# Hybrid transformer layer with causal attention, gMLP branch and gated convolutional feed-forward

A Trainium2 kernel in Tile, and a series of changes to it. Each change is traced through the code, then its result is given.

The kernel runs one transformer layer over 1,024 tokens: a gMLP branch and an eight-head causal attention, a layer norm, a feed-forward block with short convolution and GELU, and a final gated stage. Matrix products split fp32 operands into a rounded high part and a remainder, and `mm3` adds three partial products in PSUM. Attention walks 32 units (query pair `I`, head `h`) in numbered slots: scores are issued ahead of their use, `due` and `later` hold deferred work, and `flush(3)` keeps the value products three slots behind the transposes. The feed-forward products use a seven-product block scheme in which `CHAIN` names the PSUM bank that accumulates each product and `OUT` or `DEST` the output block. Instructions are issued in code order under `tc.manual_schedule()`; tags such as `pg` (24 slots), `w` (12) and `raw` (2) share SBUF slots, and Tile adds the waits between engines.

## The inputs

The reference program's inputs, by name, type and shape:

~~~text
x: float32 [1, 1024, 1024]
p: float32 [1, 1, 1024, 256]
positions: int32 [1, 1024]
w_in: float32 [1, 1024, 2560]
ln_z_g: float32 [1, 512]
ln_z_b: float32 [1, 512]
w_s: float32 [1, 8, 128, 128]
b_s: float32 [1, 8, 128]
w_o: float32 [1, 1024, 1024]
ln1_g: float32 [1, 1024]
ln1_b: float32 [1, 1024]
w_ff_a: float32 [1, 1024, 2816]
w_ff_b: float32 [1, 1024, 2816]
conv_w: float32 [1, 3, 2816]
conv_b: float32 [1, 2816]
w_ff_down: float32 [1, 2816, 1024]
ln2_g: float32 [1, 1024]
ln2_b: float32 [1, 1024]
w_ple_gate: float32 [1, 1024, 1024]
b_ple_gate: float32 [1, 1024]
w_ple_in: float32 [1, 256, 1024]
ln3_g: float32 [1, 1024]
ln3_b: float32 [1, 1024]
~~~

## The kernel

This version passes the check below. Parts that the changes do not touch are left out, as marked.

~~~python
import collections
import math
from contextlib import ExitStack
import concourse.bass as bass
import concourse.tile as tile
from concourse import mybir
from concourse._compat import with_exitstack
import concourse._compat as _compat
def _warn_once_fixed(msg, *args, **kwargs):
    kwargs.pop("level", None)
    pass
_compat.warn_once_per_call_stack = _warn_once_fixed
_compat.log.warn_once_per_call_stack = _warn_once_fixed
try:
    import concourse.bass as _b
    _b.log.warn_once_per_call_stack = _warn_once_fixed
except Exception:
    pass
F32 = mybir.dt.float32
F32R = mybir.dt.float32r
I32 = mybir.dt.int32
AF = mybir.ActivationFunctionType
OP = mybir.AluOpType
PSUM = bass.MemoryType.PSUM
DRAM = bass.MemoryType.DRAM
S = 1024
DM = 1024
NT = S // 128
KB = DM // 128
H = 8
DH = 64
DFF = 2816
NF = DFF // 128
NG = NF // 2
DPLE = 256
ALPHA = 2.0 ** 0.25
EPS = 1e-5
NEG = -1e30
INV_FREQ = [1.0, 0.1939227432012558, 0.03760603070259094, 0.007292664609849453,
            0.0014142135623842478, 0.00027424818836152554, 5.3182957344688475e-05,
            1.0313385246263351e-05]
MAGIC = 12582912.0
TWO_PI = (6.28125, 0.0019350051879882812, 3.0199159819567e-07)
PI_CLAMP = 3.1415925
@with_exitstack
def hybrid_layer(ctx, tc, x, xT, pT, pos, w_in, ln_z_g, ln_z_b, w_sT, b_sT, w_o,
# ... lines 47 to 49 left out
    PE, ACT, DVE, POOL, SP = nc.tensor, nc.scalar, nc.vector, nc.gpsimd, nc.sync
    ctx.enter_context(tc.manual_schedule())
    consts = ctx.enter_context(tc.tile_pool(name="consts", bufs=1))
    pool = ctx.enter_context(tc.tile_pool(name="pool", bufs=1))
    small = ctx.enter_context(tc.tile_pool(name="small", bufs=2))
    dram = ctx.enter_context(tc.tile_pool(name="dram", bufs=1, space=DRAM))
    def big(shape, dt, name):
        return pool.tile(shape, dt, name=name, tag="L", bufs=3)
    def page(shape, dt, name):
        return pool.tile(shape, dt, name=name, tag="pg", bufs=24)
    def wpage(shape, dt, name):
        return pool.tile(shape, dt, name=name, tag="w", bufs=12)
    def rawpage(shape):
        return pool.tile(shape, F32, name="raw", tag="raw", bufs=2)
    psR = ctx.enter_context(tc.tile_pool(name="psR", bufs=1, space=PSUM, side="right"))
    psL, n_t, n_d = [], [0], [0]
    def psum_left(name):
        close_psum()
        cm = tc.tile_pool(name=name, bufs=2, space=PSUM)
        psL.extend([cm.__enter__(), cm])
    def close_psum():
        if psL:
            psL[1].__exit__(None, None, None)
            psL.clear()
    def ps1(tag):
        if tag == "T":
            tag = ("D1", "B", "B")[n_t[0] % 3]
            n_t[0] += 1
        if tag == "P":
            return psL[0].tile([128, 512], F32, name=tag, tag=tag, bufs=4)
        if tag in ("S", "O"):
            return psL[0].tile([128, 512], F32, name=tag, tag=tag, bufs=2)
        return psR.tile([128, 512], F32, name=tag, tag=tag, bufs=2 if tag == "B" else 1)
    def psA(name):
        return psL[0].tile([128, 1024], F32, name=name, tag="A", bufs=2)
    def psB(name):
        return ps1("B")
    def psD(name):
        n_d[0] += 1
        return ps1(f"D{(n_d[0] + 1) % 2}")
    def copy(eng, dst, src):
        if eng is ACT:
            ACT.activation(dst, src, AF.Copy)
        else:
            eng.tensor_copy(dst, src)
    def split(hi, lo, src, hi_eng=ACT, lo_eng=DVE):
        copy(hi_eng, hi, src)
        lo_eng.tensor_tensor(lo, src, hi.bitcast(F32), OP.subtract)
    def load_w(src, shape, name, hi_eng=ACT, lo_eng=POOL, parts=1, alloc=wpage):
# ... lines 99 to 104 left out
        for q in range(parts):
            sl = slice(q * n, (q + 1) * n)
            split(hi[:, sl], lo[:, sl], raw[:, sl], hi_eng, lo_eng)
        return hi, lo
    def mm3(ps, sh, sl, mh, ml, first, last, chain=False):
        PE.matmul(ps, sh, mh, start=first, stop=False, skip_group_check=chain)
        PE.matmul(ps, sh, ml, start=False, stop=False, skip_group_check=chain)
        PE.matmul(ps, sl, mh, start=False, stop=last, skip_group_check=chain)
    def bcast(dst, vec, n, eng=SP):
        eng.dma_start(dst, bass.AP(tensor=vec.tensor, offset=vec.offset, ap=[[0, 128], [1, n]]))
        return dst
    ctx.callback(close_psum)
    psum_left("psA1")
    ident = consts.tile([128, 128], F32, name="ident")
    mask = consts.tile([128, S], F32, name="mask")
    posi = consts.tile([128, NT], I32, name="posi")
    inv = consts.tile([128, 8], F32, name="inv")
    bs = consts.tile([128, H], F32, name="bs")
    cw = consts.tile([128, NF, 4], F32, name="cw")
    warm = wpage([128, 512], mybir.dt.bfloat16, "warm")
    DVE.memset(warm, 0.0)
    neghalf = consts.tile([128, 1], F32, name="neghalf")
    POOL.memset(neghalf, -0.5)
    negone = consts.tile([128, 2], F32, name="negone")
    POOL.memset(negone, -1.0)
    cos_t = consts.tile([128, NT, 8], F32, name="cos_t")
    sin_t = consts.tile([128, NT, 8], F32, name="sin_t")
    def ln_stats(src, n, eps=EPS):
        nch = n // 512
        st = small.tile([128, 2, 6], F32, name="st", bufs=2)
        for c in range(nch):
            DVE.bn_stats(st[:, c, :], src[:, c * 512:(c + 1) * 512])
        return ln_rs(st[:, 0:nch, :], eps)
    def ln_rs(st, eps):
        mv = small.tile([128, 2], F32, name="mv", bufs=3)
        DVE.bn_aggr(mv, st)
        rs = small.tile([128, 1], F32, name="rs", bufs=3)
        POOL.tensor_scalar(rs, mv[:, 1:2], eps, None, op0=OP.add)
        POOL.tensor_tensor(rs, rs, neghalf, OP.pow)
        return mv, rs
    def ln_dve(dst, src, mv, rs, g_bc, b_bc):
        DVE.scalar_tensor_tensor(dst, src, mv[:, 0:1], g_bc, op0=OP.subtract, op1=OP.mult)
        DVE.scalar_tensor_tensor(dst, dst, rs[:, 0:1], b_bc, op0=OP.mult, op1=OP.add)
    def ln_act_pool(dst, src, mv, rs, g_bc, b_bc):
        nb = small.tile([128, 1], F32, name="nb", bufs=2)
        DVE.scalar_tensor_tensor(nb, mv[:, 0:1], -1.0, rs, op0=OP.mult, op1=OP.mult)
        ACT.activation(dst, src, AF.Identity, bias=nb[:, 0:1], scale=rs[:, 0:1])
        POOL.tensor_tensor(dst, dst, g_bc, OP.mult)
        POOL.tensor_tensor(dst, dst, b_bc, OP.add)
    x1acc_d = dram.tile([NT, 128, DM], F32, name="x1acc_d")
    x1_d = dram.tile([NT, 128, DM], F32, name="x1_d")
    hid_d = dram.tile([NG, 128, 7, 512], F32, name="hid_d")
    xh = [[None] * 4 for _ in range(2)]
    xl = [[None] * 4 for _ in range(2)]
    def load_x(kh, tp, parts=1):
        raw = page([128, 4, 256], F32, "xraw")
        xh[kh][tp] = page([128, 4, 256], F32R, "xh")
        xl[kh][tp] = page([128, 4, 256], F32R, "xl")
        st = 4 // parts
        for k in range(0, 4, st):
            SP.dma_start(raw[:, k:k + st, :], xT[kh, tp, :, k:k + st, :])
        for k in range(0, 4, st):
            split(xh[kh][tp][:, k:k + st, :], xl[kh][tp][:, k:k + st, :], raw[:, k:k + st, :])
    def xs(a, k, i):
        return a[k // 4][i // 2][:, k % 4, (i % 2) * 128:(i % 2 + 1) * 128]
    class Loader:
        def __init__(self, srcs, shape, name, lo_eng=POOL):
            self.srcs, self.shape, self.name, self.lo_eng = srcs, shape, name, lo_eng
            self.done = []
        def load(self, n=1):
            for _ in range(n):
                self.done.append(load_w(self.srcs[len(self.done)], self.shape, self.name, lo_eng=self.lo_eng))
        def __getitem__(self, k):
            return self.done[k]
    def group(g, lo_eng=DVE):
        return Loader([w_in[g, s] for s in range(4)], [128, 2, 512], "wi", lo_eng)
    W = []
# ... lines 182 to 216 left out
    W = Wu
# ... lines 218 to 220 left out
    def z_norm(i, zz, stats):
        ln_dve(zz, zz, *stats, gbz[:, 0, :], gbz[:, 1, :])
        split(znh[:, i, :], znl[:, i, :], zz)
# ... lines 224 to 236 left out
    def dense_pair(j, W, pa):
        for k in range(KB):
            mh = W[k // 2][0][:, k % 2, :]
            ml = W[k // 2][1][:, k % 2, :]
            for t in range(2):
                i = 2 * j + t
                mm3(pa[:, t * 512:(t + 1) * 512], xs(xh, k, i), xs(xl, k, i), mh, ml, k == 0, k == KB - 1)
            yield
    def run(gen):
        for _ in gen:
            pass
    u = big([128, NT, 512], F32, "u")
    def gmlp(ch):
        for g in range(H):
            ps = (psB if g % 2 else psD)("gps")[:, 0:256]
# ... lines 252 to 258 left out
    def gm_T(i):
        gt = psB("gt")
        for k in range(4):
            PE.transpose(gt[:, k * 128:(k + 1) * 128], u[:, i, k * 128:(k + 1) * 128], ident)
        gm = page([128, 2, 512], F32R, "gm")
        split(gm[:, 0, :], gm[:, 1, :], gt)
        gms[i] = gm
    def wo_mm(ps, a, hf, WO):
        cs = slice(hf * 512, (hf + 1) * 512)
        for k in range(4):
            mm3(ps, a(0, k), a(1, k), WO[k][0][:, cs], WO[k][1][:, cs], k == 0, k == 3)
    WOL = Loader([w_o[4 + k] for k in range(4)], [128, 1024], "wol", DVE)
# ... lines 271 to 341 left out
    KE = big([128, 4, S], F32R, "KE")
    KO = big([128, 4, S], F32R, "KO")
    VL = big([128, 4, H, 128], F32R, "VL")
    VP = {}
    def vs(kb):
        if kb < 4:
            return VL[:, kb]
        if kb not in VP:
            VP[kb] = page([128, H, 128], F32R, "VP")
        return VP[kb]
    W = Wv
# ... lines 353 to 363 left out
    def rope(tok, j):
        tv = tok.rearrange("p a (h d) -> p a h d", h=H)
        cb = cos_t[:, 2 * j:2 * j + 2, None, :].to_broadcast([128, 2, H, 8])
        sb = sin_t[:, 2 * j:2 * j + 2, None, :].to_broadcast([128, 2, H, 8])
        r = page([128, 4, 2, H, 8], F32, "rt")
        x1 = tv[:, :, :, 0:8]
        x2 = tv[:, :, :, 8:16]
        POOL.tensor_tensor(r[:, 0], x1, cb, OP.mult)
        POOL.tensor_tensor(r[:, 1], x2, sb, OP.mult)
        POOL.tensor_tensor(r[:, 2], x2, cb, OP.mult)
        POOL.tensor_tensor(r[:, 3], x1, sb, OP.mult)
        POOL.tensor_tensor(x1, r[:, 0], r[:, 1], OP.subtract)
        POOL.tensor_tensor(x2, r[:, 2], r[:, 3], OP.add)
    def tok_T(tok, t, tag="B"):
        kt = ps1(tag)
        for k in range(4):
            PE.transpose(kt[:, k * 128:(k + 1) * 128], tok[:, t, k * 128:(k + 1) * 128], ident)
        return kt.rearrange("p (a b) -> p a b", a=4)
    def k_post(j, tok, t):
        kt = tok_T(tok, t)
        ts = slice((2 * j + t) * 128, (2 * j + t + 1) * 128)
        copy(ACT, KE[0:64, :, ts], kt[0:64])
        copy(ACT, KO[64:128, :, ts], kt[64:128])
        DVE.tensor_tensor(KE[64:128, :, ts], kt[0:64], KE[0:64, :, ts].bitcast(F32), OP.subtract)
        DVE.tensor_tensor(KO[0:64, :, ts], kt[64:128], KO[64:128, :, ts].bitcast(F32), OP.subtract)
    QE, QO, QL = {}, {}, {}
    def q_post(j, t):
        tok = q_toks[j]
        if t == 0:
            QE[j] = page([128, 4, 256], F32R, "qe")
            QO[j] = page([128, 4, 256], F32R, "qo")
            QL[j] = page([128, 4, 256], F32R, "ql")
        qe, qo, ql = QE[j], QO[j], QL[j]
        kt = tok_T(tok, t, "T")
        ts = slice(t * 128, (t + 1) * 128)
        copy(ACT, qe[0:64, :, ts], kt[0:64])
        copy(ACT, qo[64:128, :, ts], kt[64:128])
        copy(ACT, qo[0:64, :, ts], kt[64:128])
        def rest():
            copy(DVE, qe[64:128, :, ts], kt[0:64])
            DVE.tensor_tensor(ql[0:64, :, ts], kt[0:64], qe[0:64, :, ts].bitcast(F32), OP.subtract)
            DVE.tensor_tensor(ql[64:128, :, ts], kt[64:128], qo[64:128, :, ts].bitcast(F32), OP.subtract)
        return rest
    W = Wk
    Wq = group(0)
    post = None
    for j in range(4):
        pa = psA("kps")
        g = dense_pair(j, W, pa)
        if post is not None:
            for t in range(2):
                for _ in range(5 - 3 * t):
# ... lines 416 to 426 left out
    W = Wq
    q_toks = {}
    def q_dense(j):
        tok = page([128, 2, 512], F32, "tok")
        for t in range(2):
            ps = ps1("O") if j == 1 and t == 1 else ps1("D0")
            i = 2 * j + t
            for k in range(KB):
                mm3(ps, xs(xh, k, i), xs(xl, k, i), W[k // 2][0][:, k % 2, :], W[k // 2][1][:, k % 2, :],
                    k == 0, k == KB - 1)
                if k % 2 == 1 and k < KB - 1:
                    yield
            ACT.activation(tok[:, t, :], ps, AF.Copy, scale=0.125)
            yield
        rope(tok, j)
        q_toks[j] = tok
    pa = psA("qps")
    g = dense_pair(0, W, pa)
    for t in range(2):
        for _ in range(5 - 3 * t):
            next(g)
        k_post(*post, t)
    run(g)
    q_toks[0] = page([128, 2, 512], F32, "tok")
    ACT.activation(q_toks[0].rearrange("p a b -> p (a b)"), pa, AF.Copy, scale=0.125)
    rope(q_toks[0], 0)
    psum_left("psSO")
    WOU = []
    def load_wou():
        for k in range(4):
# ... lines 457 to 463 left out
            for hf in range(2):
                cs = slice(hf * 512, (hf + 1) * 512)
                copy(ACT, hi[:, cs], raw[:, cs])
                yield
                POOL.tensor_tensor(lo[:, cs], raw[:, cs], hi[:, cs].bitcast(F32), OP.subtract)
            if k == 0:
                yield
    unit_state = {}
    mixes = {}
    def unit_PV(I, h, m, pt):
        st = unit_state[I, h]
        if m == 0:
            st["o"] = ps1("O")
        o = st["o"]
        for kb in (2 * m, 2 * m + 1):
            full = kb <= 2 * I
            src = (kb - 2 * m) * 256
            osl = o[:, 0:256] if full else o[:, 128:256]
            wd = 256 if full else 128
            v = vs(kb)[:, h, :]
            for hl in range(2):
                PE.matmul(osl, v, pt[:, hl, src:src + wd], start=kb == 0 and hl == 0,
                          stop=kb == 2 * I + 1 and hl == 1)
    def unit_out(I, h):
        st = unit_state.pop((I, h))
        o = st["o"]
        p, odd = divmod(h, 2)
        if h == 0:
            mixes[I] = wpage([128, 4, 256], F32, "mixf")
        r, r2 = (slice(64, 128), slice(0, 64)) if odd else (slice(0, 64), slice(64, 128))
        ot = small.tile([128, 256], F32, name="ot", bufs=1)
        copy(ACT, ot[r], o[r2, 0:256])
        mix = mixes[I][r, p, :]
        later.append(lambda: DVE.tensor_tensor(mix, o[r, 0:256], ot[r], OP.add))
    x1 = {}
    lnp = []
    def ln1_gen(i, quick):
        xr = x1[i]
        st = small.tile([128, 2, 6], F32, name="st", bufs=2)
        for c in range(2):
            DVE.bn_stats(st[:, c, :], xr[:, c * 512:(c + 1) * 512])
            if not quick:
                yield
        mv = small.tile([128, 2], F32, name="mv", bufs=3)
        DVE.bn_aggr(mv, st)
        rs = small.tile([128, 1], F32, name="rs", bufs=3)
        POOL.tensor_scalar(rs, mv[:, 1:2], EPS, None, op0=OP.add)
        POOL.tensor_tensor(rs, rs, neghalf, OP.pow)
        if quick:
            ln_dve(xr, xr, mv, rs, *lnp)
            SP.dma_start(x1_d[i], xr)
            return
        yield
        nb = small.tile([128, 1], F32, name="nb", bufs=2)
        POOL.tensor_scalar(nb, mv[:, 0:1], rs[:, 0:1], -1.0, op0=OP.mult, op1=OP.mult)
        yield
        yield
        yield
        ACT.activation(xr, xr, AF.Identity, bias=nb[:, 0:1], scale=rs[:, 0:1])
        yield
        for par, op in ((lnp[0], OP.mult), (lnp[1], OP.add)):
            for hf in range(2):
                cs = slice(hf * 512, (hf + 1) * 512)
                POOL.tensor_tensor(xr[:, cs], xr[:, cs], par[:, cs], op)
                yield
                yield
        SP.dma_start(x1_d[i], xr)
    sides = []
    def advance():
        for g in list(sides):
            if next(g, "end") == "end":
                sides.remove(g)
    mix_hl = {}
    def mix_pages():
        return wpage([128, 4, 256], F32R, "mixh"), wpage([128, 4, 256], F32R, "mixl")
    def early_mix(I):
        mh, ml = mix_hl[I] = mix_pages()
        mf = mixes[I]
        copy(ACT, mh[:, 0:3], mf[:, 0:3])
        later.append(lambda: DVE.tensor_tensor(ml[:, 0:3], mf[:, 0:3], mh[:, 0:3].bitcast(F32), OP.subtract))
    def wo_up(I):
        if not lnp:
            lnp.append(bcast(page([128, DM], F32, "g1"), ln1_g, DM))
            lnp.append(bcast(page([128, DM], F32, "b1"), ln1_b, DM))
        mf = mixes.pop(I)
        mh, ml = mix_hl.pop(I, None) or mix_pages()
        for t in range(2):
            xr = x1[2 * I + t] = page([128, DM], F32, "x1")
            SP.dma_start(xr, x1acc_d[2 * I + t])
        for ps in ((slice(3, 4),) if I == 3 else (slice(0, 2), slice(2, 4))):
            copy(ACT, mh[:, ps], mf[:, ps])
            yield "stop"
            DVE.tensor_tensor(ml[:, ps], mf[:, ps], mh[:, ps].bitcast(F32), OP.subtract)
        if I < 3:
            yield "stop"
        for t in range(2):
            xr = x1[2 * I + t]
            ts = slice(t * 128, (t + 1) * 128)
            for hf in range(2):
                cs = slice(hf * 512, (hf + 1) * 512)
                ps = ps1("D1" if I == 3 and hf else "D0")
                for k in range(4):
                    mm3(ps, mh[:, k, ts], ml[:, k, ts], WOU[k][0][:, cs], WOU[k][1][:, cs], k == 0, k == 3)
                    if k < 3:
                        yield
                DVE.tensor_tensor(xr[:, cs], xr[:, cs], ps, OP.add)
                yield "stop"
            sides.append(ln1_gen(2 * I + t, I == 3))
    def s_chunks(I):
        out = []
        for part in range(2):
            n = (2 * I + part + 1) * 128
            out += [(part, c0, min(512, n - c0), c0 + 512 >= n) for c0 in range(0, n, 512)]
        return out
    def unit_S(I, h, chunk):
        part, c0, w_, last = chunk
        st = unit_state.setdefault((I, h), {})
        n = (2 * I + part + 1) * 128
        p, odd = divmod(h, 2)
        ts = slice(part * 128, (part + 1) * 128)
        q_hi = (QO if odd else QE)[I][:, p, ts]
        K = KO if odd else KE
        r = slice(64, 128) if odd else slice(0, 64)
        q_lo = QL[I][r, p, ts]
        if part == 0 and c0 == 0:
            st["den"] = small.tile([128, 2], F32, name="den", bufs=5)
            st["nmx"] = small.tile([128, 4], F32, name="nmx", bufs=5)
            st["sp"] = page([128, S], F32, "sp")
            st[0] = st["sp"][:, 0:n]
        elif part == 1 and c0 == 0:
            if I < 2:
                st[1] = st["sp"][:, n - 128:2 * n - 128]
            else:
                st["sp2"] = page([128, S], F32, "sp2")
                st[1] = st["sp2"][:, 0:n]
        if I == 0 and part == 1:
            o = st["ps"][:, 128:128 + w_]
        else:
            o = ps1("S")
            st["ps"] = o
            o = o[:, 0:w_]
        PE.matmul(o, q_hi, K[:, p, c0:c0 + w_], start=True, stop=False)
        PE.matmul(o, q_lo, K[r, p, c0:c0 + w_], start=False, stop=True)
        m0 = S - n + c0
        acc = st["nmx"][:, 2 * part + c0 // 512:2 * part + c0 // 512 + 1]
        prev = 3e38 if c0 == 0 else st["nmx"][:, 2 * part:2 * part + 1]
        if last:
            st["m", part] = acc
        dst = st[part][:, c0:c0 + w_]
        def ttr():
            DVE.tensor_tensor_reduce(dst, o, mask[:, m0:m0 + w_], op0=OP.add, op1=OP.min,
                                     accum_out=acc, scale=-1.0, scalar=prev)
        return ttr
    def unit_exp(I, h, part):
        st = unit_state[I, h]
        ACT.activation(st[part], st[part], AF.Exp, bias=st["m", part], scale=-1.0,
                       accum_out=st["den"][:, part:part + 1])
    def unit_norm(I, h):
        st = unit_state[I, h]
        rd = small.tile([128, 2], F32, name="rd", bufs=4)
        POOL.tensor_tensor(rd, st["den"], negone, OP.pow)
        for part in range(2):
            POOL.tensor_scalar(st[part], st[part], rd[:, part:part + 1], 1.0, op0=OP.mult, op1=OP.mult)
    def unit_T(I, h, m):
        st = unit_state[I, h]
        pp = ps1("T")
        blocks = [(0, 2 * m), (1, 2 * m)] + ([(0, 2 * m + 1)] if m < I else []) + [(1, 2 * m + 1)]
        for n, (part, kb) in enumerate(blocks):
            PE.transpose(pp[:, n * 128:(n + 1) * 128], st[part][:, kb * 128:(kb + 1) * 128], ident)
        w_ = len(blocks) * 128
        pt = page([128, 2, 512], F32R, "pt")
        copy(ACT, pt[:, 0, 0:w_], pp[:, 0:w_])
        later.append(lambda: DVE.tensor_tensor(pt[:, 1, 0:w_], pp[:, 0:w_], pt[:, 0, 0:w_].bitcast(F32),
                                               OP.subtract))
        return pt
    units = [(I, h) for I in range(4) for h in range(H)]
    pages_of = [1 if I < 2 else 2 for I, h in units]
    due = []
    later = []
    queue = []
    def pump(k):
        for _ in range(k):
            while queue:
                r = next(queue[0], "end")
                if r != "end":
                    break
                queue.pop(0)
            if queue and r == "stop":
                return
    def attention(plan):
        slot = 0
        s_ptr = 0
        pending = []
        outs = []
        def flush(keep):
            while len(pending) > keep:
                a = pending.pop(0)
                unit_PV(*a)
                if a[2] == a[0]:
                    outs.append(a[:2])
        for n in range(-3, len(units)):
            if n in plan:
                plan[n]()
            news = []
            v = s_ptr
            if v < len(units) and v - n <= 3 and sum(pages_of[max(n, 0):v + 1]) <= 6:
                news = [(v, ch) for ch in s_chunks(units[v][0])]
                s_ptr += 1
            banks = units[n][0] + 1 if n >= 0 else 1
            for m in range(banks):
                take = -(-len(news) // (banks - m))
                ttrs = [unit_S(*units[v], ch) for v, ch in news[:take]]
                for f in ttrs + later:
                    f()
                later.clear()
                for d in [d for d in due if d[0] <= slot]:
                    due.remove(d)
                    d[2]()
                for v, ch in news[:take]:
                    if ch[3]:
                        due.append((slot + 1, "e", lambda v=v, p=ch[0]: unit_exp(*units[v], p)))
                        if ch[0] == 1:
                            due.append((slot + 2, "n", lambda v=v: unit_norm(*units[v])))
                news = news[take:]
                if n >= 0:
                    I, h = units[n]
                    pt = unit_T(I, h, m)
                    pending.append((I, h, m, pt))
                    flush(3)
                if posts and slot >= posts[0][0] and posts[0][1] in q_toks:
                    later.append(q_post(*posts.pop(0)[1:]))
                pump(rate[0])
                for o in outs:
                    unit_out(*o)
                outs.clear()
                advance()
                slot += 1
        for f in later:
            f()
        later.clear()
        flush(0)
        for o in outs:
            unit_out(*o)
        for d in due:
            d[2]()
        for f in later:
            f()
    class XOp:
        def __init__(self, alloc):
            self.hl = alloc()
        def dst(self, hl, j):
            cs = slice(j * 128, (j + 1) * 128)
            if len(self.hl) == 1:
                return [(self.hl[0][:, hl, :, cs], slice(0, 4))]
            return [(self.hl[2 * hl + c][:, :, cs], slice(2 * c, 2 * c + 2)) for c in range(2)]
        def mov(self, hl, k):
            if len(self.hl) == 1:
                return self.hl[0][:, hl, k, :]
            return self.hl[2 * hl + k // 2][:, k % 2, :]
    def op_big():
        return [big([128, 2, 4, 512], F32R, "xop")]
    def op_pages(alloc):
        return lambda: [alloc([128, 2, 512], F32R, "xop") for _ in range(4)]
# ... lines 727 to 729 left out
    def t_pair(eng, j):
        e, o = x1[2 * j], x1[2 * j + 1]
        t = tc12[j] = page([128, DM], F32, "tc12")
        eng.tensor_tensor(t[:, 0:512], o[:, 0:512], e[:, 0:512], OP.subtract)
        eng.tensor_tensor(t[:, 512:1024], o[:, 512:1024], t[:, 0:512], OP.subtract)
    def t_pair2(eng, j):
        o = x1[2 * j + 1]
        t = tc34[j] = page([128, DM], F32, "tc34")
        eng.tensor_tensor(t[:, 0:512], o[:, 512:1024], o[:, 0:512], OP.subtract)
    def t_pair3(eng, j):
        e, t = x1[2 * j], tc34[j]
        eng.tensor_tensor(t[:, 512:1024], e[:, 512:1024], tc12[j][:, 512:1024], OP.subtract)
    def op_src(op, j):
        if op == "B11":
            return x1[2 * j][:, 0:512]
        if op == "B21":
            return x1[2 * j][:, 512:1024]
        if op == "B22":
            return x1[2 * j + 1][:, 512:1024]
        t = tc12 if op in ("T1", "T2") else tc34
        return t[j][:, 0:512] if op in ("T1", "T3") else t[j][:, 512:1024]
    def op_T(op, j, tag="B", defer=False):
        if op not in xops:
            xops[op] = XOp(op_alloc[op])
        ps = ps1(tag)
        src = op_src(op, j)
        for k in range(4):
            PE.transpose(ps[:, k * 128:(k + 1) * 128], src[:, k * 128:(k + 1) * 128], ident)
        pv = ps.rearrange("p (a b) -> p a b", a=4)
        his, los = xops[op].dst(0, j), xops[op].dst(1, j)
        for hi, sl in his:
            copy(ACT, hi, pv[:, sl])
        def sub():
            for (hi, sl), (lo, _) in zip(his, los):
                DVE.tensor_tensor(lo, pv[:, sl], hi.bitcast(F32), OP.subtract)
        if defer:
            later.append(sub)
        else:
            sub()
    def xt_gen():
        for j in range(2):
            for op in ("B11", "B21"):
                op_T(op, j, tag="S", defer=True)
                yield "stop"
# ... lines 774 to 789 left out
    def at_12():
        pump(20)
        sides.append(wou)
    def at_17():
        while next(wou, "end") != "end":
            pass
        rate[0] = 2
        queue.append(wo_up(0))
    def at_20():
        queue.append(wo_up(1))
    def at_25():
        rate[0] = 1
        queue.append(wo_up(2))
    attention({12: at_12, 17: at_17, 20: at_20, 25: at_25,
               30: lambda: queue.append(xt_gen()), 31: lambda: early_mix(3)})
    pump(100)
    raws = {}
    def load_raw(w, g, e):
        src = w_a if w == 0 else w_b
        r = rawpage([128, DM]) if e == 0 else wpage([128, DM], F32, "wraw")
        SP.dma_start(r, src[2 * g + e])
        raws[w, e] = r
    SEQ = ("A11", "A12", "S2", "S1", "S3", "S4", "A22")
    XOPS = ("B11", "B21", "T2", "T1", "T3", "B22", "T4")
    wops, s24 = {}, {}
    LO, HI = slice(0, 512), slice(512, 1024)
    def prep_s(w, eng):
        r0, r1 = raws[w, 0], raws[w, 1]
        t = s24[w] = page([128, DM], F32, "s24")
        eng.tensor_tensor(r0[:, LO], r0[:, LO], r1[:, LO], OP.subtract)
        eng.tensor_tensor(t[:, LO], r1[:, HI], r0[:, LO], OP.subtract)
    def prep(q, alloc=None, eng=POOL):
        if q >= NG * 14:
            return
        g, r = divmod(q, 14)
        p, w = divmod(r, 2)
        op = SEQ[p]
        alloc = alloc or wpage
        r0, r1 = raws[w, 0], raws.get((w, 1))
        if op == "S2":
            if g:
                prep_s(w, DVE)
            t = s24[w]
            DVE.tensor_tensor(t[:, HI], r0[:, HI], t[:, LO], OP.subtract)
            DVE.tensor_tensor(r1[:, LO], r1[:, LO], r1[:, HI], OP.add)
        src = {"A11": (r0, LO), "A12": (r0, HI), "S2": (s24.get(w), LO), "S3": (r0, LO), "A22": (r1, HI),
               "S1": (r1, LO), "S4": (s24.get(w), HI)}[op]
        t = alloc([128, 2, 4, 128], F32R, "wop")
        split(t[:, 0].rearrange("p a b -> p (a b)"), t[:, 1].rearrange("p a b -> p (a b)"), src[0][:, src[1]],
              ACT, eng)
        wops[q] = t
        if op == "S3" and g + 1 < NG:
            load_raw(w, g + 1, 0)
        if op == "A22" and g + 1 < NG:
            load_raw(w, g + 1, 1)
    banks, ctile, tt = {}, {}, {}
    CHAIN = "XYXZXZX"
    OUT = ((0, 0), (0, 0), (0, 1), (1, 1), (1, 1), (0, 1), (1, 0))
    def eo(t, e):
        return t.rearrange("p (j e c) -> p e j c", e=2, c=128)[:, e]
    def blk(t):
        return t.rearrange("p (j c) -> p j c", c=128)
    def product(q, cs=slice(0, 512)):
        g, r = divmod(q, 14)
        p, w = divmod(r, 2)
        c = CHAIN[p]
        if p in (0, 1, 3) and cs.start == 0:
            banks[c, w] = ps1("P" if c == "X" else ("D0", "D1")[w] if c == "Z" or g == 0 else "B")
        bank = banks[c, w]
        t, x = wops[q], xops[XOPS[p]]
        if cs.stop == 512:
            del wops[q]
        for k in range(4):
            mm3(bank[:, cs], t[:, 0, k, :], t[:, 1, k, :], x.mov(0, k)[:, cs], x.mov(1, k)[:, cs],
                k == 0 and p in (0, 1, 3) and cs.start == 0, k == 3, True)
    def evac(q):
        g, r = divmod(q, 14)
        p, w = divmod(r, 2)
        if p == 0:
            ctile[g, w, 0] = page([128, S], F32, "ct")
        if p == 3:
            ctile[g, w, 1] = page([128, S], F32, "ct")
        e, o = OUT[p]
        dst = eo(ctile[g, w, e], o)
        bank = blk(banks[CHAIN[p], w])
        if p in (0, 2, 3, 6):
            copy(ACT, dst, bank)
        else:
            DVE.tensor_tensor(dst, dst, bank, OP.add)
    def conv1(g, e):
        f = 2 * g + e
        c = ctile.pop((g, 0, e))
        t = tt[g, e] = page([128, S], F32, "ht")
        ACT.activation(t, c, AF.Identity, bias=cw[:, f, 3:4], scale=cw[:, f, 2:3])
        DVE.scalar_tensor_tensor(t[:, 1:S], c[:, 0:S - 1], cw[:, f, 1:2], t[:, 1:S], op0=OP.mult, op1=OP.add)
        DVE.scalar_tensor_tensor(t[:, 2:S], c[:, 0:S - 2], cw[:, f, 0:1], t[:, 2:S], op0=OP.mult, op1=OP.add)
    def conv2(g, e):
        ACT.activation(tt[g, e], tt[g, e], AF.Gelu)
    def conv3(g, e):
        POOL.tensor_tensor(tt[g, e], tt[g, e], ctile[g, 1, e], OP.mult)
    def hid_out(g):
# ... lines 891 to 894 left out
        DVE.tensor_tensor(blk(c1[:, LO]), eo(t1, 0), blk(c0[:, HI]), OP.subtract)
        DVE.tensor_tensor(blk(c1[:, HI]), eo(t0, 1), eo(t1, 1), OP.add)
        hv = hid_d[g].rearrange("p o (j c) -> p o j c", c=128)
        SP.dma_start(hv[:, 0], eo(t0, 0))
        SP.dma_start(hv[:, 1], eo(t1, 0))
        SP.dma_start(hv[:, 2], eo(t1, 1))
        SP.dma_start(hid_d[g][:, 3:5, :], c0.rearrange("p (a b) -> p a b", a=2))
        SP.dma_start(hid_d[g][:, 5:7, :], c1.rearrange("p (a b) -> p a b", a=2))
    HIDX = {"A11": 0, "A12": 1, "A22": 2, "S3": 3, "S2": 4, "S4": 5, "S1": 6}
    n = 0
    for r in wo_up(3):
# ... lines 906 to 911 left out
        if n in (8, 10):
            op_T("B11" if n == 8 else "B21", 2)
        if n in (7, 8, 10, 11):
            prep(n - 7 if n < 9 else n - 8, page, DVE if n < 9 else POOL)
        if n in (7, 9):
            load_raw(n // 9, 0, 1)
        if n in (1, 3):
            t_pair2(DVE, n // 3)
        if n in (9, 12):
            op_T("T2", n // 12)
        advance()
    psum_left("psP")
    prep_s(0, POOL)
    for q in range(4):
        product(q, slice(0, 256))
        if q == 0:
            op_T("B11", 3)
            while sides:
                advance()
            t_pair(DVE, 3)
            prep_s(1, POOL)
        if q == 1:
            op_T("B21", 3)
        if q == 2:
            op_T("T2", 2)
    DSEQ = ("A11", "A12", "S2", "S1", "S3", "S4", "A22")
    wd0, wd1 = [], []
    aops, bops, araw = {}, {}, {}
    def load_wd0(q):
        wd0.append(big([128, 4, DM], F32, "wd0"))
        for g in range(4 * q, min(4 * q + 4, NG)):
            SP.dma_start(wd0[q][:, g % 4, LO], w_down[2 * g, :, LO])
    def load_wd1(n):
        for g in range(len(wd1), min(len(wd1) + n, NG)):
            wd1.append(page([128, DM], F32, "wd1"))
            SP.dma_start(wd1[g][:, LO], w_down[2 * g + 1, :, LO])
    def load_wd_rest(n):
        for _ in range(min(n, len(rest))):
            g = rest.pop(0)
            SP.dma_start(wd0[g // 4][:, g % 4, HI], w_down[2 * g, :, HI])
            SP.dma_start(wd1[g][:, HI], w_down[2 * g + 1, :, HI])
    rest = list(range(NG))
    def load_x1(n):
        for i in order[len(x1r):len(x1r) + n]:
            x1r.append(i)
            x1[i] = page([128, DM], F32, "x1r")
            SP.dma_start(x1[i], x1_d[i])
    x1r = []
    order = [0, 2, 4, 6, 1, 3, 5, 7]
    starts = [(p, g) for p in range(7) for g in range(0, NG, 2)]
    def fetch():
        if not starts:
            return
        p, g = starts.pop(0)
        m = min(2, NG - g)
        r = rawpage([128, 2, 512])
        SP.dma_start(r[:, 0:m, :], hid_d[g:g + m].rearrange("g p o n -> p g o n")[:, :, HIDX[DSEQ[p]], :])
        for c in range(m):
            araw[p * NG + g + c] = r
    def add_down(n):
        for first, f in ((12, 0), (18, 1), (23, 2), (29, 3)):
# ... lines 973 to 979 left out
            elif f == 1:
                DVE.tensor_tensor(b11, b12, b11, OP.add)
            elif f == 2:
                DVE.tensor_tensor(b21, b21, b11, OP.subtract)
            else:
                DVE.tensor_tensor(b11, b22, b11, OP.subtract)
    def prep_down(n):
        if n >= 7 * NG:
            return
        p, g = divmod(n, NG)
        ra = araw.pop(n)[:, g % 2, :]
        A = aops[n] = wpage([128, 2, 512], F32R, "aop")
        split(A[:, 0], A[:, 1], ra)
        if g % 2 or g == NG - 1:
            fetch()
        w0 = wd0[g // 4][:, g % 4, :]
        if p in (0, 2, 3):
            src = w0[:, LO]
        elif p == 4:
            src = w0[:, HI]
        else:
            src = wd1[g][:, HI if p == 5 else LO]
        B = bops[n] = wpage([128, 2, 512], F32R, "bop")
        split(B[:, 0], B[:, 1], src)
    swap = {2: lambda: load_wd0(0), 3: lambda: (fetch(), fetch()), 4: lambda: load_wd0(1),
            6: lambda: load_wd0(2), 9: lambda: load_wd1(2), 11: lambda: prep_down(0), 12: lambda: load_wd1(2),
            13: lambda: prep_down(1)}
    first = {1: "T2 3", 2: "B22 0", 3: "T1 0 T1 1", 4: "T1 2 T1 3", 5: "T3 0 T3 1", 6: "T3 2 T3 3",
             7: "B22 1 B22 2", 8: "B22 3", 9: "T4 0 T4 1", 10: "T4 2 T4 3"}
    todo = collections.defaultdict(list)
    LOOK = 5
    for q in range(NG * 14):
        if q >= 14 * (NG - 1) and q % 14 in swap:
            swap[q % 14]()
        product(q, slice(256, 512) if q < 4 else slice(0, 512))
        if q > 0:
            evac(q - 1)
# ... lines 1017 to 1019 left out
        if 0 < q < 5:
            t_pair3(POOL, q - 1)
        a = first.get(q, "").split()
        for op, j in zip(a[::2], a[1::2]):
            op_T(op, int(j))
        for f, *a in todo.pop(q, ()):
            f(*a)
        if q + LOOK >= 4:
# ... lines 1028 to 1030 left out
        if q % 14 == 0:
            g = q // 14
            for d, f, e in ((12, conv1, 0), (13, conv2, 0), (14, conv3, 0), (14, conv1, 1), (15, conv2, 1),
                            (16, conv3, 1), (18, hid_out, None)):
                todo[q + d].append((f, g) if e is None else (f, g, e))
    DEST = [(0, 0), (0, 0), (0, 1), (1, 1), (1, 1), (0, 1), (1, 0)]
    dbank = {}
    touched = set()
    evq = []
    def evac_down(e, hf, j, bank):
        d = x1[2 * j + e][:, HI if hf else LO]
        if (e, hf, j) in touched:
            DVE.tensor_tensor(d, d, bank, OP.add)
        else:
            touched.add((e, hf, j))
            DVE.scalar_tensor_tensor(d, d, ALPHA, bank, op0=OP.mult, op1=OP.add)
    def drain(k):
        for _ in range(min(k, len(evq))):
            evac_down(*evq.pop(0))
    def down_product(p, hook=None):
        c = CHAIN[p]
        if p in (0, 1, 3):
            dbank[c] = [ps1(t) for t in (("P",) * 4 if p == 0 else ("B", "B", "D0", "D1"))]
        bank = dbank[c]
        for g in range(NG):
            n = p * NG + g
            A, B = aops.pop(n), bops.pop(n)
            for j in range(4):
                cs = slice(j * 128, (j + 1) * 128)
                mm3(bank[j], A[:, 0, cs], A[:, 1, cs], B[:, 0], B[:, 1], g == 0 and p in (0, 1, 3), g == NG - 1, True)
            if n == 0:
                evac(14 * NG - 1)
            for f, *a in todo.pop(14 * NG + n, ()):
                f(*a)
            add_down(n)
            prep_down(n + 2)
            if p == 0:
                load_wd1(1)
            if 7 <= n < 11 or 21 <= n < 25:
                load_x1(1)
            if 9 <= n:
                load_wd_rest(1)
            if n != NG:
                drain(2)
            if hook:
                hook(g)
        evq.extend((*DEST[p], j, bank[j]) for j in range(4))
    for p in range(5):
        down_product(p)
    wg, graw = {}, {}
    wgh, wgl0 = [None, None], []
    def load_gate(k):
        graw[k] = page([128, DM], F32, "graw")
        SP.dma_start(graw[k], w_gate[k])
    def split_gate(k):
        if wgh[k // 4] is None:
            wgh[k // 4] = big([128, 4, DM], F32R, "wgh")
        if k == 0:
# ... lines 1089 to 1094 left out
    def load_ple(k):
        plraw.append(page([128, DM], F32, "plraw"))
        SP.dma_start(plraw[-1], w_ple[k] if k < 2 else pT[k - 2])
    def split_ple():
        hi, lo = page([128, DM], F32R, "plh"), page([128, DM], F32R, "pll")
        split(hi, lo, plraw.pop(0), ACT, POOL if len(pl) % 2 else DVE)
        pl.append((hi, lo))
    g2 = bcast(page([128, DM], F32, "g2"), ln2_g, DM, SP)
    b2 = bcast(page([128, DM], F32, "b2"), ln2_b, DM, SP)
    x2T = {}
    def x2_T(i, split_banks=False):
        x2h = page([128, KB, 128], F32R, "x2h")
        x2l = page([128, KB, 128], F32R, "x2l")
# ... lines 1108 to 1121 left out
    def gate(i, nxt, mid):
# ... lines 1123 to 1127 left out
        st = small.tile([128, 3, 6], F32, name="st3", bufs=1)
# ... lines 1129 to 1161 left out
    def ln2(i):
        mv, rs = ln_stats(x1[i], DM)
        return lambda: ln_dve(x1[i], x1[i], mv, rs, g2, b2)
    rests = []
    def hook5(g):
        for k, a, b in ((4, 1, 3), (5, 2, 4), (6, 3, 5), (7, 4, 6), (0, 6, 8), (1, 7, 9), (2, 8, 10), (3, 9, 11)):
            if g == a:
                load_gate(k)
            if g == b:
                split_gate(k)
# ... lines 1172 to 1197 left out
def kernel(**inputs):
# ... lines 1199 to 1239 left out
    for name, v in lay.items():
        v = np.ascontiguousarray(v)
        arrays[f"in_{name}_dram"] = v
        args[name] = nc.dram_tensor(f"in_{name}_dram", v.shape, mybir.dt.from_np(v.dtype),
                                    kind="ExternalInput").ap()
    args["out"] = nc.dram_tensor("out_0_dram", (S, DM), F32, kind="ExternalOutput").ap()
# ... lines 1246 to 1250 left out
~~~

## The check

Each version is built for the chip and then run in the instruction-level simulator with its race detector on. The run must end, and the outputs must be finite and agree with the reference within bounds. A version can fail by a data race (a PSUM bank conflict among them), a semaphore race, a deadlock, NaN or inf, wrong values, a read of memory that it has not written, or a refusal by the build. The simulator fills memory that was never written with NaN and refuses most reads of bytes that still belong to an earlier tile. Tile gives a tile its slot at its first write; tiles of one tag take their slots in the order in which the code first writes them, while other ready work may be reordered; a deadlock over slots is found when the kernel is built.

## Change 1, to the kernel above

~~~diff
--- before.py
+++ after.py
@@ -827,8 +827,7 @@
         alloc = alloc or wpage
         r0, r1 = raws[w, 0], raws.get((w, 1))
         if op == "S2":
-            if g:
-                prep_s(w, DVE)
+            prep_s(w, DVE)
             t = s24[w]
             DVE.tensor_tensor(t[:, HI], r0[:, HI], t[:, LO], OP.subtract)
             DVE.tensor_tensor(r1[:, LO], r1[:, LO], r1[:, HI], OP.add)
@@ -921,7 +920,6 @@
             op_T("T2", n // 12)
         advance()
     psum_left("psP")
-    prep_s(0, POOL)
     for q in range(4):
         product(q, slice(0, 256))
         if q == 0:
@@ -929,7 +927,6 @@
             while sides:
                 advance()
             t_pair(DVE, 3)
-            prep_s(1, POOL)
         if q == 1:
             op_T("B21", 3)
         if q == 2:
~~~

The change drops the two early `prep_s` calls on `POOL` and has `prep` run `prep_s(w, DVE)` at every `S2`, the first group included. Two things are to be checked: whether the `s24` pages, now first written later in the order of tag `pg`, get slots without a circular wait, and whether `r0[:, LO]` is still unmodified when `A11` is split and reduced exactly once before `S2`.

`prep_s` takes its page from tag `pg`, 24 slots, at `eng.tensor_tensor(t[:, LO], r1[:, HI], r0[:, LO], OP.subtract)`; the last reader is the `S4` split. Only the start moves, in group 0, to a later point, so those two `s24` pages are held for less of the program. The printed page that passes ahead is the `tc12` page of `t_pair(DVE, 3)`, on DVE in front of `S2`. The old `DVE.tensor_tensor(t[:, HI], r0[:, HI], t[:, LO], OP.subtract)` already waited for the `POOL` write, so nothing behind it on DVE's in-order queue freed that slot. The new first write stands just ahead of that same line on that queue, and closes no circle.

`A11` is `q` = 0 and 1, split by `prep` at `n` = 7 and 8. `S2` is `q` = 4 and 5, and `prep_s` now has that one call site: one call per `w` and group. Its in-place subtract follows the `A11` reads, and it reads `r1[:, LO]` before the `OP.add` line changes it. `S3` then splits a value reduced once.

Verdict: it passes the check.

Result: the version passed the check.

## Change 2, to the kernel above

This one passes the check and is taken as given; a later change starts from it.

~~~diff
--- before.py
+++ after.py
@@ -469,6 +469,7 @@
             if k == 0:
                 yield
     unit_state = {}
+    dens, rds, rbs = {}, {}, {}
     mixes = {}
     def unit_PV(I, h, m, pt):
         st = unit_state[I, h]
~~~

## Change 3, on top of change 2

This one passes the check and is taken as given; some later changes start from it.

~~~diff
--- before.py
+++ after.py
@@ -125,7 +125,7 @@
     DVE.memset(warm, 0.0)
     neghalf = consts.tile([128, 1], F32, name="neghalf")
     POOL.memset(neghalf, -0.5)
-    negone = consts.tile([128, 2], F32, name="negone")
+    negone = consts.tile([128, 4], F32, name="negone")
     POOL.memset(negone, -1.0)
     cos_t = consts.tile([128, NT, 8], F32, name="cos_t")
     sin_t = consts.tile([128, NT, 8], F32, name="sin_t")
@@ -386,14 +386,15 @@
         copy(ACT, KO[64:128, :, ts], kt[64:128])
         DVE.tensor_tensor(KE[64:128, :, ts], kt[0:64], KE[0:64, :, ts].bitcast(F32), OP.subtract)
         DVE.tensor_tensor(KO[0:64, :, ts], kt[64:128], KO[64:128, :, ts].bitcast(F32), OP.subtract)
-    QE, QO, QL = {}, {}, {}
+    QE, QO, QLE, QLO = {}, {}, {}, {}
     def q_post(j, t):
         tok = q_toks[j]
         if t == 0:
             QE[j] = page([128, 4, 256], F32R, "qe")
             QO[j] = page([128, 4, 256], F32R, "qo")
-            QL[j] = page([128, 4, 256], F32R, "ql")
-        qe, qo, ql = QE[j], QO[j], QL[j]
+            QLE[j] = page([128, 4, 256], F32R, "qle")
+            QLO[j] = page([128, 4, 256], F32R, "qlo")
+        qe, qo, qle, qlo = QE[j], QO[j], QLE[j], QLO[j]
         kt = tok_T(tok, t, "T")
         ts = slice(t * 128, (t + 1) * 128)
         copy(ACT, qe[0:64, :, ts], kt[0:64])
@@ -401,8 +402,10 @@
         copy(ACT, qo[0:64, :, ts], kt[64:128])
         def rest():
             copy(DVE, qe[64:128, :, ts], kt[0:64])
-            DVE.tensor_tensor(ql[0:64, :, ts], kt[0:64], qe[0:64, :, ts].bitcast(F32), OP.subtract)
-            DVE.tensor_tensor(ql[64:128, :, ts], kt[64:128], qo[64:128, :, ts].bitcast(F32), OP.subtract)
+            DVE.tensor_tensor(qle[0:64, :, ts], kt[0:64], qe[0:64, :, ts].bitcast(F32), OP.subtract)
+            DVE.tensor_tensor(qlo[64:128, :, ts], kt[64:128], qo[64:128, :, ts].bitcast(F32), OP.subtract)
+            copy(POOL, qle[64:128, :, ts], qle[0:64, :, ts].bitcast(F32))
+            copy(POOL, qlo[0:64, :, ts], qlo[64:128, :, ts].bitcast(F32))
         return rest
     W = Wk
     Wq = group(0)
@@ -476,6 +479,10 @@
         if m == 0:
             st["o"] = ps1("O")
         o = st["o"]
+        if m == 0 and h % 2:
+            rb = rbs.pop((I, h // 2))
+            for part in range(2):
+                PE.transpose(o[:, 256 + part * 128:384 + part * 128], rb[:, part, :], ident)
         for kb in (2 * m, 2 * m + 1):
             full = kb <= 2 * I
             src = (kb - 2 * m) * 256
@@ -485,6 +492,10 @@
             for hl in range(2):
                 PE.matmul(osl, v, pt[:, hl, src:src + wd], start=kb == 0 and hl == 0,
                           stop=kb == 2 * I + 1 and hl == 1)
+        if m == I and h % 2 == 0:
+            rb = rbs[I, h // 2] = small.tile([128, 2, 128], F32, name="rb", bufs=1)
+            copy(POOL, rb.rearrange("p a (b c) -> p a b c", c=64),
+                 rds.pop((I, h // 2))[:, :, :, None].to_broadcast([128, 2, 2, 64]))
     def unit_out(I, h):
         st = unit_state.pop((I, h))
         o = st["o"]
@@ -492,10 +503,12 @@
         if h == 0:
             mixes[I] = wpage([128, 4, 256], F32, "mixf")
         r, r2 = (slice(64, 128), slice(0, 64)) if odd else (slice(0, 64), slice(64, 128))
-        ot = small.tile([128, 256], F32, name="ot", bufs=1)
-        copy(ACT, ot[r], o[r2, 0:256])
         mix = mixes[I][r, p, :]
-        later.append(lambda: DVE.tensor_tensor(mix, o[r, 0:256], ot[r], OP.add))
+        copy(ACT, mix, o[r2, 0:256])
+        later.append(lambda: DVE.tensor_tensor(mix, o[r, 0:256], mix, OP.add))
+        if odd:
+            both = mixes[I][:, p, :]
+            later.append(lambda: DVE.tensor_tensor(both, both, o[:, 256:512], OP.mult))
     x1 = {}
     lnp = []
     def ln1_gen(i, quick):
@@ -584,10 +597,11 @@
         ts = slice(part * 128, (part + 1) * 128)
         q_hi = (QO if odd else QE)[I][:, p, ts]
         K = KO if odd else KE
-        r = slice(64, 128) if odd else slice(0, 64)
-        q_lo = QL[I][r, p, ts]
+        q_lo = (QLO if odd else QLE)[I][:, p, ts]
         if part == 0 and c0 == 0:
-            st["den"] = small.tile([128, 2], F32, name="den", bufs=5)
+            if not odd:
+                dens[I, p] = small.tile([128, 2, 2], F32, name="den", bufs=4)
+            st["den"] = dens[I, p]
             st["nmx"] = small.tile([128, 4], F32, name="nmx", bufs=5)
             st["sp"] = page([128, S], F32, "sp")
             st[0] = st["sp"][:, 0:n]
@@ -604,7 +618,7 @@
             st["ps"] = o
             o = o[:, 0:w_]
         PE.matmul(o, q_hi, K[:, p, c0:c0 + w_], start=True, stop=False)
-        PE.matmul(o, q_lo, K[r, p, c0:c0 + w_], start=False, stop=True)
+        PE.matmul(o, q_lo, K[:, p, c0:c0 + w_], start=False, stop=True)
         m0 = S - n + c0
         acc = st["nmx"][:, 2 * part + c0 // 512:2 * part + c0 // 512 + 1]
         prev = 3e38 if c0 == 0 else st["nmx"][:, 2 * part:2 * part + 1]
@@ -618,13 +632,11 @@
     def unit_exp(I, h, part):
         st = unit_state[I, h]
         ACT.activation(st[part], st[part], AF.Exp, bias=st["m", part], scale=-1.0,
-                       accum_out=st["den"][:, part:part + 1])
-    def unit_norm(I, h):
-        st = unit_state[I, h]
-        rd = small.tile([128, 2], F32, name="rd", bufs=4)
-        POOL.tensor_tensor(rd, st["den"], negone, OP.pow)
-        for part in range(2):
-            POOL.tensor_scalar(st[part], st[part], rd[:, part:part + 1], 1.0, op0=OP.mult, op1=OP.mult)
+                       accum_out=st["den"][:, part, h % 2:h % 2 + 1])
+        if part == 1 and h % 2:
+            rd = rds[I, h // 2] = small.tile([128, 2, 2], F32, name="rd", bufs=5)
+            POOL.tensor_tensor(rd.rearrange("p a b -> p (a b)"),
+                               dens.pop((I, h // 2)).rearrange("p a b -> p (a b)"), negone, OP.pow)
     def unit_T(I, h, m):
         st = unit_state[I, h]
         pp = ps1("T")
@@ -683,8 +695,6 @@
                 for v, ch in news[:take]:
                     if ch[3]:
                         due.append((slot + 1, "e", lambda v=v, p=ch[0]: unit_exp(*units[v], p)))
-                        if ch[0] == 1:
-                            due.append((slot + 2, "n", lambda v=v: unit_norm(*units[v])))
                 news = news[take:]
                 if n >= 0:
                     I, h = units[n]
~~~

## Change 4, on top of change 3

~~~diff
--- before.py
+++ after.py
@@ -387,13 +387,20 @@
         DVE.tensor_tensor(KE[64:128, :, ts], kt[0:64], KE[0:64, :, ts].bitcast(F32), OP.subtract)
         DVE.tensor_tensor(KO[0:64, :, ts], kt[64:128], KO[64:128, :, ts].bitcast(F32), OP.subtract)
     QE, QO, QLE, QLO = {}, {}, {}, {}
+    q_lows = []
+    def zero_q_lows():
+        e, o = page([128, 4, 256], F32R, "qle"), page([128, 4, 256], F32R, "qlo")
+        POOL.memset(e[64:128].bitcast(F32), 0.0)
+        POOL.memset(o[0:64].bitcast(F32), 0.0)
+        q_lows.append((e, o))
     def q_post(j, t):
         tok = q_toks[j]
         if t == 0:
             QE[j] = page([128, 4, 256], F32R, "qe")
             QO[j] = page([128, 4, 256], F32R, "qo")
-            QLE[j] = page([128, 4, 256], F32R, "qle")
-            QLO[j] = page([128, 4, 256], F32R, "qlo")
+            if j:
+                zero_q_lows()
+            QLE[j], QLO[j] = q_lows.pop()
         qe, qo, qle, qlo = QE[j], QO[j], QLE[j], QLO[j]
         kt = tok_T(tok, t, "T")
         ts = slice(t * 128, (t + 1) * 128)
@@ -404,8 +411,6 @@
             copy(DVE, qe[64:128, :, ts], kt[0:64])
             DVE.tensor_tensor(qle[0:64, :, ts], kt[0:64], qe[0:64, :, ts].bitcast(F32), OP.subtract)
             DVE.tensor_tensor(qlo[64:128, :, ts], kt[64:128], qo[64:128, :, ts].bitcast(F32), OP.subtract)
-            copy(POOL, qle[64:128, :, ts], qle[0:64, :, ts].bitcast(F32))
-            copy(POOL, qlo[0:64, :, ts], qlo[64:128, :, ts].bitcast(F32))
         return rest
     W = Wk
     Wq = group(0)
@@ -450,6 +455,7 @@
             next(g)
         k_post(*post, t)
     run(g)
+    zero_q_lows()
     q_toks[0] = page([128, 2, 512], F32, "tok")
     ACT.activation(q_toks[0].rearrange("p a b -> p (a b)"), pa, AF.Copy, scale=0.125)
     rope(q_toks[0], 0)
@@ -494,7 +500,7 @@
                           stop=kb == 2 * I + 1 and hl == 1)
         if m == I and h % 2 == 0:
             rb = rbs[I, h // 2] = small.tile([128, 2, 128], F32, name="rb", bufs=1)
-            copy(POOL, rb.rearrange("p a (b c) -> p a b c", c=64),
+            copy(ACT, rb.rearrange("p a (b c) -> p a b c", c=64),
                  rds.pop((I, h // 2))[:, :, :, None].to_broadcast([128, 2, 2, 64]))
     def unit_out(I, h):
         st = unit_state.pop((I, h))
@@ -584,13 +590,18 @@
                 yield "stop"
             sides.append(ln1_gen(2 * I + t, I == 3))
     def s_chunks(I):
+        if I == 0:
+            return [[(0, 0, 128, True, 0), (1, 0, 256, True, 128)]]
+        if I == 2:
+            return [[(0, 0, 512, False, 0)], [(1, 0, 512, False, 0)],
+                    [(0, 512, 128, True, 0), (1, 512, 256, True, 128)]]
         out = []
         for part in range(2):
             n = (2 * I + part + 1) * 128
-            out += [(part, c0, min(512, n - c0), c0 + 512 >= n) for c0 in range(0, n, 512)]
+            out += [[(part, c0, min(512, n - c0), c0 + 512 >= n, 0)] for c0 in range(0, n, 512)]
         return out
     def unit_S(I, h, chunk):
-        part, c0, w_, last = chunk
+        part, c0, w_, last, off = chunk
         st = unit_state.setdefault((I, h), {})
         n = (2 * I + part + 1) * 128
         p, odd = divmod(h, 2)
@@ -611,12 +622,9 @@
             else:
                 st["sp2"] = page([128, S], F32, "sp2")
                 st[1] = st["sp2"][:, 0:n]
-        if I == 0 and part == 1:
-            o = st["ps"][:, 128:128 + w_]
-        else:
-            o = ps1("S")
-            st["ps"] = o
-            o = o[:, 0:w_]
+        if off == 0:
+            st["ps"] = ps1("S")
+        o = st["ps"][:, off:off + w_]
         PE.matmul(o, q_hi, K[:, p, c0:c0 + w_], start=True, stop=False)
         PE.matmul(o, q_lo, K[:, p, c0:c0 + w_], start=False, stop=True)
         m0 = S - n + c0
@@ -685,17 +693,17 @@
             banks = units[n][0] + 1 if n >= 0 else 1
             for m in range(banks):
                 take = -(-len(news) // (banks - m))
-                ttrs = [unit_S(*units[v], ch) for v, ch in news[:take]]
+                news, now = news[take:], [(v, ch) for v, chs in news[:take] for ch in chs]
+                ttrs = [unit_S(*units[v], ch) for v, ch in now]
                 for f in ttrs + later:
                     f()
                 later.clear()
                 for d in [d for d in due if d[0] <= slot]:
                     due.remove(d)
                     d[2]()
-                for v, ch in news[:take]:
+                for v, ch in now:
                     if ch[3]:
                         due.append((slot + 1, "e", lambda v=v, p=ch[0]: unit_exp(*units[v], p)))
-                news = news[take:]
                 if n >= 0:
                     I, h = units[n]
                     pt = unit_T(I, h, m)
@@ -838,8 +846,7 @@
         alloc = alloc or wpage
         r0, r1 = raws[w, 0], raws.get((w, 1))
         if op == "S2":
-            if g:
-                prep_s(w, DVE)
+            prep_s(w, DVE)
             t = s24[w]
             DVE.tensor_tensor(t[:, HI], r0[:, HI], t[:, LO], OP.subtract)
             DVE.tensor_tensor(r1[:, LO], r1[:, LO], r1[:, HI], OP.add)
@@ -932,7 +939,6 @@
             op_T("T2", n // 12)
         advance()
     psum_left("psP")
-    prep_s(0, POOL)
     for q in range(4):
         product(q, slice(0, 256))
         if q == 0:
~~~

The change zeroes the unused halves of `qle` and `qlo`, copies `rb` on `ACT`, packs score chunks into shared banks, and edits where `prep_s` is called. Two things are to be checked: whether chunks sharing one `S` bank keep their scores until each `ttr` reads them, and whether `raws[w, 0][:, LO]` has `raws[w, 1][:, LO]` subtracted exactly once per group for both `w`.

For `I == 2` the chunks `(0, 512, 128, True, 0)` and `(1, 512, 256, True, 128)` use columns 0:128 and 128:384 of one `S` bank. Each chunk's two matmuls are issued together, so the first sum is closed when the second chunk's `start=True` comes. By the Trainium skill's PSUM page that flag clears the bank's written bits and leaves the data. No later matmul of this bank writes 0:128, so both `ttr` calls read their own scores. `I == 0` shares in the same way.

`prep` now runs `prep_s(w, DVE)` at every `S2`. The early `prep_s(0, POOL)` is gone, so `w = 0` is reduced once. `prep_s(1, POOL)` still stands under `if q == 0:` before the main loop. For `w = 1` in group 0, write a, c, d for A11, A21, A22. The first call makes `r0[:, LO]` a − c. The second, at `q` = 5, subtracts the untouched `r1[:, LO]` again: a − 2c.

`S3` is then off by −c, `S2` (d − a + 2c) by +c, and `S4` by −c. Products 2, 4 and 5 of group 0 carry that into `ctile[0, 1, ...]`, which `conv3` multiplies into the hidden values.

Verdict: it gives wrong values.

Result: the version gave wrong values.

~~~text
output 0 (1, 1024, 1024): relative error 2.648e-02 (under 2e-2 is asked for); farthest at (0, 909, 269): -0.08906511217355728 for -0.33109813928604126
~~~

## Change 5, to the kernel above

~~~diff
--- before.py
+++ after.py
@@ -1048,16 +1048,14 @@
         for _ in range(min(k, len(evq))):
             evac_down(*evq.pop(0))
     def down_product(p, hook=None):
-        c = CHAIN[p]
-        if p in (0, 1, 3):
-            dbank[c] = [ps1(t) for t in (("P",) * 4 if p == 0 else ("B", "B", "D0", "D1"))]
-        bank = dbank[c]
+        tags = ("B", "B", "D0", "D1") if p in (1, 3, 5) else ("P",) * 4
+        bank = [ps1(t) for t in tags]
         for g in range(NG):
             n = p * NG + g
             A, B = aops.pop(n), bops.pop(n)
             for j in range(4):
                 cs = slice(j * 128, (j + 1) * 128)
-                mm3(bank[j], A[:, 0, cs], A[:, 1, cs], B[:, 0], B[:, 1], g == 0 and p in (0, 1, 3), g == NG - 1, True)
+                mm3(bank[j], A[:, 0, cs], A[:, 1, cs], B[:, 0], B[:, 1], g == 0, g == NG - 1)
             if n == 0:
                 evac(14 * NG - 1)
             for f, *a in todo.pop(14 * NG + n, ()):
~~~

The change gives every `down_product` four newly allocated banks, starts accumulation afresh at `g == 0` for each `p`, and drops the skipped group check. Two things are to be checked: whether each bank handed to `evac_down` holds the sum that `DEST` and `CHAIN` require for its output block, and whether `evq` has drained a tag's earlier banks before `ps1` reuses their slots.

`CHAIN` is `XYXZXZX`: products 0, 2, 4 and 6 share X, products 3 and 5 share Z, and product 1 has Y. `evac_down` adds one bank to one block. By `DEST`, block (0, 1) takes X after product 2 and Z after product 5; (1, 1) takes Z after product 3 and X after product 4; (1, 0) takes X after product 6. Those entries are running sums, for example products 0 + 2 + 4 + 6 for (1, 0).

Now each `p` has a new `bank`, and `g == 0` sets `start` in every one. Each bank holds its own product only. Block (0, 1) lacks products 0 and 3, (1, 1) lacks 0 and 2, and (1, 0) lacks 0, 2 and 4. Only (0, 0), products 0 and 1, is whole.

The slots do hold. `P` has four slots, `B` two, `D0` and `D1` one each, and a tag set returns after two products. The four `evq` entries of `p` leave by `drain(2)` in two steps during `p + 1`, skipping only `n == NG`, well inside its 11 groups. Three of four output blocks receive incomplete sums for every `j`.

Verdict: it gives wrong values.

Result: the version gave wrong values.

~~~text
output 0 (1, 1024, 1024): relative error 1.748e-01 (under 2e-2 is asked for); farthest at (0, 498, 965): -1.4240421056747437 for -0.25180524587631226
~~~

## Change 6, on top of change 3

~~~diff
--- before.py
+++ after.py
@@ -634,7 +634,7 @@
         ACT.activation(st[part], st[part], AF.Exp, bias=st["m", part], scale=-1.0,
                        accum_out=st["den"][:, part, h % 2:h % 2 + 1])
         if part == 1 and h % 2:
-            rd = rds[I, h // 2] = small.tile([128, 2, 2], F32, name="rd", bufs=5)
+            rd = rds[I, h // 2] = small.tile([128, 2, 2], F32, name="rd", bufs=3)
             POOL.tensor_tensor(rd.rearrange("p a b -> p (a b)"),
                                dens.pop((I, h // 2)).rearrange("p a b -> p (a b)"), negone, OP.pow)
     def unit_T(I, h, m):
~~~

The change lowers the number of slots for the `rd` reciprocal tiles in `unit_exp` from five to three. Two things are to be checked: whether at most three `rd` tiles are ever live between the `pow` in `unit_exp` and the copy to `rb` in `unit_PV`, and whether the `POOL` queue places each releasing copy ahead of the `pow` that needs its slot.

`slot` is 0 at `n = -3`, and while `I` is 0 each iteration is one slot. Unit `v` is scored in slot `v` and its exponentials come one slot later, so the `pow` of pair k (odd unit 2k + 1) is in slot 2k + 2. `unit_T` of unit 2k is in slot 2k + 3, and `flush(3)` delays its `unit_PV` by three, so the copy out of `rd` is in slot 2k + 6. Within a slot `due` precedes `flush(3)`: slot 6 holds the tiles of pairs 0, 1 and 2. Later iterations are longer. The 16 `pow` slots are 2, 4, 6, 8, 10, 13, 17, 21, 25, 33, 39, 45, 51, 59, 67, 75, and the copies 6, 8, 10, 12, 15, 19, 23, 27, 32, 38, 44, 50, 57, 65, 73, 81. Three is the peak.

Both instructions are on `POOL`. The `pow` of pair k + 3 stands at least two slots behind the copy of pair k. That copy waits for its own `pow` and for the one `rb` slot, which the transposes of pair k − 1, issued earlier in `unit_PV`, release. Neither waits for a later `pow`.

Verdict: it passes the check.

Result: the version passed the check.

## Change 7, on top of change 3

~~~diff
--- before.py
+++ after.py
@@ -479,10 +479,6 @@
         if m == 0:
             st["o"] = ps1("O")
         o = st["o"]
-        if m == 0 and h % 2:
-            rb = rbs.pop((I, h // 2))
-            for part in range(2):
-                PE.transpose(o[:, 256 + part * 128:384 + part * 128], rb[:, part, :], ident)
         for kb in (2 * m, 2 * m + 1):
             full = kb <= 2 * I
             src = (kb - 2 * m) * 256
~~~

The change removes from `unit_PV` the block that, for odd heads, pops `rb` from `rbs` and transposes its two parts into `o[:, 256:512]`. Two things are to be checked: whether the single `rb` slot comes free for each next head pair, and whether `o[:, 256:512]` holds the pair's reciprocals when `unit_out` multiplies `both` by it.

`rb` has one slot, `bufs=1`, and is written by `copy(POOL, ...)` when an even head reaches `m == I`. The removed transposes were its only readers. A tile's slot is released when its accessors are done, and the copy is now the only accessor; the entry left in `rbs` is just a Python handle. The slot is free for each next pair, so nothing waits there.

For an odd head `unit_PV` takes a new tile with `ps1("O")`, 512 columns in one bank. Its matmuls write `osl`, which is `o[:, 0:256]` or `o[:, 128:256]`. The first has `start=True`, which touches written bits and no data outside its output. With the transposes gone, no instruction writes columns 256 to 511 of this tile.

`unit_out` for an odd head still appends `DVE.tensor_tensor(both, both, o[:, 256:512], OP.mult)`. Head 1 of `I = 0` is the first to reach it. Those 1,024 bytes per partition belong to whatever held the bank before, so the multiply reads outside anything its tile wrote. On a chip it would scale both heads by stale bytes in place of reciprocals.

Verdict: it reads memory that it has not written, or goes out of bounds.

Result: the version read memory that it had not written, or went out of bounds.

~~~text
RuntimeError: Attempt to read data for psum tensor O_2121 (id: 90) accessed memory that's potentially conflicting with
  - O_1871 (line 81, id: 71)
~~~
